# Two mixing layers with neighborhood attention, gated recurrence, Fourier mixing, dilated attention

A Trainium2 kernel in Tile, and a series of changes to it. Each change is traced through the code, then its result is given.

The kernel runs 2048 tokens of width 1024 through two layers: neighborhood attention (`Na`) and a chunked gated recurrence (`Ml`), then a Fourier branch (`Four`) and dilated attention (`Dil`). Operands of the projections and of both attentions are split into two F16 halves, the tensor engine forms the products in PSUM, and the vector, scalar and Pool engines do scaling, exponentials and the splits, while DMAs on the sync queue move and transpose data. Most SBUF working storage is one tile, `arena`, which the Python class `Arena` cuts into `Buf` and `Ring` pieces with `take` and `done`; small scratch and PSUM tiles come from pools with a fixed number of buffers per tag. `pipeline` builds a list of steps in which later stages trail by an offset, and `merge` interleaves several such lists, one whole callable at a time. The framework orders accesses to the same bytes in code order, so a piece of the arena is safe only while the Python bookkeeping gives it one owner.

## The inputs

The reference program's inputs, by name, type and shape:

~~~text
x: float32 [1, 2048, 1024]
c: float32 [1, 1024]
w_ada: float32 [1, 1024, 3072]
b_ada: float32 [1, 3072]
norm_w: float32 [1, 1024]
w_in: float32 [1, 1024, 4624]
b_in: float32 [1, 4624]
conv_w: float32 [1, 5, 1024]
conv_b: float32 [1, 1024]
rpb: float32 [1, 8, 15, 31]
ml_norm_w: float32 [1, 512]
w_out: float32 [1, 1024, 1024]
final_norm_w: float32 [1024]
norm_w_2: float32 [1024]
w_in_2: float32 [1024, 6144]
q_norm_w_2: float32 [24, 64]
k_norm_w_2: float32 [24, 64]
w_fourier_2: float32 [8, 64, 64]
w_out_2: float32 [1024, 1024]
~~~

## The kernel

This version passes the check below. Parts that the changes do not touch are left out, as marked.

~~~python
from contextlib import ExitStack
import numpy as np
import concourse.bass as bass
import concourse.tile as tile
from concourse import bass_isa, mybir
from concourse._compat import with_exitstack
F32 = mybir.dt.float32
F16 = mybir.dt.float16
BF = mybir.dt.bfloat16
I32 = mybir.dt.int32
AF = mybir.ActivationFunctionType
OP = mybir.AluOpType
AX = mybir.AxisListType
PSUM = bass.MemoryType.PSUM
T = 2048
D = 1024
NT = T // 128
KT = D // 128
EPS = 1e-6
BIG = 1e30
CFG = (1, 4, 16)
DBG = {}
MARKS = []
LAST = [None]
def merge(*streams):
    streams = [list(x) for x in streams if x]
    total = [sum(c for c, _ in x) or 1.0 for x in streams]
    done = [0.0] * len(streams)
    pos = [0] * len(streams)
    out = []
    while True:
        best = None
        for i, x in enumerate(streams):
            if pos[i] < len(x):
                f = (done[i] + 0.5 * x[pos[i]][0]) / total[i]
                if best is None or f < best[0]:
                    best = (f, i)
        if best is None:
            return out
        i = best[1]
        out.append(streams[i][pos[i]])
        done[i] += streams[i][pos[i]][0]
        pos[i] += 1
def pipeline(items, stages):
    out = []
    n = len(items)
    for k in range(n + max(o for o, _, _ in stages)):
        for o, c, st in stages:
            if 0 <= k - o < n:
                out.append((c, lambda st=st, it=items[k - o]: st(it)))
    return out
class Arena:
    def __init__(self, t, n):
        self.t, self.h = t, t.bitcast(F16)
        self.free = [(0, n)]
    def take(self, want, top=False):
        n = -(-want // 32) * 32
        fit = [i for i, (o, m) in enumerate(self.free) if m >= n]
        if not fit:
            raise MemoryError(f"{n} words, free {self.free}")
        i = fit[-1 if top else 0]
        o, m = self.free[i]
        if m == n:
            self.free.pop(i)
        else:
            self.free[i] = (o, m - n) if top else (o + n, m - n)
        return Buf(self, o + m - n if top else o, n, want)
# ... lines 68 to 76 left out
class Buf:
    def __init__(self, a, o, n, used=None):
        self.a, self.o, self.n = a, o, n
        self.t = a.t[:, o:o + (used or n)]
        self.h = a.h[:, 2 * o:2 * o + 2 * (used or n)]
    def done(self):
        self.a.give(self.o, self.n)
class Ring:
    def __init__(self, arena, n, words):
        self.all = arena.take(n * words)
        o = self.all.o
        self.b = [Buf(arena, o + i * words, words) for i in range(n)]
        self.i = -1
    def next(self):
        self.i += 1
        return self.b[self.i % len(self.b)]
    def done(self):
        self.all.done()
@with_exitstack
def tile_kernel(ctx: ExitStack, tc: tile.TileContext, A, out):
    nc = tc.nc
    pe, act, dve, pool, sp = nc.tensor, nc.scalar, nc.vector, nc.gpsimd, nc.sync
    big = ctx.enter_context(tc.tile_pool(name="big", bufs=1))
    sm = ctx.enter_context(tc.tile_pool(name="sm", bufs=4))
    dram = ctx.enter_context(tc.tile_pool(name="dram", bufs=1, space=bass.MemoryType.DRAM))
    wk = ctx.enter_context(tc.tile_pool(name="wk", bufs=2))
    psx = ctx.enter_context(ExitStack())
    ps = psx.enter_context(tc.tile_pool(name="ps1", bufs=1, space=PSUM))
    AW = 31552
    ar = Arena(big.tile([128, AW], F32, name="arena"), AW)
    HP = big.tile([128, 2, KT, T], F16, name="hp")
    def dbuf(name, shape, dt=F32):
        if name in DBG:
            return DBG[name]
        return dram.tile(shape, dt, name=name)
    vh_d = dbuf("vh_d", [T, 1024], F16)
    o_na = dbuf("o_na", [T, 512])
    y_d = dbuf("y_d", [T, D])
    v_ml = dbuf("v_ml", [T, 512])
    so_d = dbuf("so_d", [T, 512])
    sz_d = dbuf("sz_d", [T, 512])
    ub_d = dbuf("ub_d", [8, T])
    gate_d = dbuf("gate_d", [1, D])
    x2_d = dbuf("x2_d", [T, D])
    u_d = dbuf("u_d", [T, 512])
    f_d = dbuf("f_d", [T, 512])
    a_d = [dbuf(f"a_d{c}", [T, 4, 132]) for c in range(3)]
    npj = npt = 2
    def pj():
        return ps.tile([128, 512], F32, tag="pj", name="pj", bufs=npj)
    def p2():
        return ps.tile([128, 1024], F32, tag="s", name="s", bufs=2)
    def pt():
        return ps.tile([128, 512], F32, tag="pt", name="pt", bufs=npt)
    def st():
        return wk.tile([128, 512], F32, tag="st", name="st", bufs=4)
    def sq_dump():
        return st().bitcast(BF)
    def mm(o, l, r, first, last, **k):
        LAST[0] = pe.matmul(o, lhsT=l, rhs=r, start=first, stop=last, **k)
    def mark(s):
        MARKS.append((s, LAST[0].ins.name))
    def stt(o, a, s, b, op0, op1, e=None):
        (e or dve).scalar_tensor_tensor(o, a, s, b, op0=op0, op1=op1)
    def tt(o, a, b, op, e=None):
        (e or dve).tensor_tensor(out=o, in0=a, in1=b, op=op)
    def ts(o, a, s1, s2, op0, op1=None, e=None):
        if op1 is None:
            (e or dve).tensor_scalar(o, a, s1, None, op0=op0)
        else:
            (e or dve).tensor_scalar(o, a, s1, s2, op0=op0, op1=op1)
    def bcast(ap, n=128):
        return bass.AP(tensor=ap.tensor, offset=ap.offset, ap=[[0, n]] + [list(p) for p in ap.ap])
    def small(tag, n, bufs=2, dt=F32):
        return sm.tile([128, n], dt, tag=tag, name=tag, bufs=bufs)
    def tiles(ap):
        return ap.rearrange("(t p) c -> p t c", p=128)
    def const(name, shape, src):
        t = big.tile(shape, src.dtype, name=name)
        sp.dma_start(out=t, in_=src)
        return t
    def col8(name, src):
        return const(name, [128, src.shape[0] // 128], src.rearrange("(j p) -> p j", p=128))
    RC = 1.0 / (0.0703125 * 0.375)
# ... lines 161 to 188 left out
    class WUnit:
        def __init__(self, src, cols, uh, mult=None, rows=None):
            self.src, self.cols, self.uh, self.mult, self.rows = src, cols, uh, mult, rows
            self.n = sum(n for _, n in cols)
        def load(self):
            self.raw = ar.take(KT * self.n, True)
            self.rv = self.raw.t[:, :KT * self.n].rearrange("p (k n) -> p k n", n=self.n)
            v = self.src.rearrange("(k p) c -> p k c", p=128)
            o = 0
            for c0, n in self.cols:
                sp.dma_start(out=self.rv[:, :, o:o + n], in_=v[:, :, c0:c0 + n])
                o += n
        def prep(self):
            step = min(KT, max(1, 1024 // self.n))
            ch = [(k, min(KT, k + step)) for k in range(0, KT, step)]
            L = []
            def begin():
                self.am = small("am", 8)
# ... lines 207 to 260 left out
        def stream(self):
            return [(0.01, self.load), (8.0, lambda: None)] + self.prep()
        def now(self):
            self.load()
            run(self.prep())
        def done(self):
            self.pair.done()
    def run(L):
        for _, f in L:
            f()
    def mm_list(kind, a, w, c0, c1):
        L = []
# ... lines 273 to 285 left out
    def group(kind, a, w, evac, c0=0, c1=None, parts=3):
        box = {}
        L = []
# ... lines 289 to 302 left out
    def tok_groups(w, evac, c0=0, c1=None, ts_=range(NT)):
        L = []
# ... lines 305 to 307 left out
    def turn(dst, src):
        sp.dma_start_transpose(out=dst, in_=src)
    def put_h(t, hh):
        turn(HP.rearrange("p s k n -> p (s k) n")[:, :, 128 * t:128 * t + 128], hh.rearrange("p s c -> p (s c)"))
    w_in, b_in = A["w_in"], A["b_in"]
    ident = const("ident", [128, 128], A["ident"])
    xr = Ring(ar, 4, 1024)
    xt = {}
    def load_x(t):
        xt[t] = xr.next().t[:, :1024]
        sp.dma_start(out=xt[t], in_=A["x"][t * 128:(t + 1) * 128, :])
    ccol = col8("ccol", A["c"])
    for t in range(2):
        load_x(t)
    badb, nwb, ada = ar.take(2048), ar.take(1024), Ring(ar, 3, 2048)
    sp.dma_start(out=badb.t[:, :2048], in_=bcast(A["b_ada"][0:2048]))
    sp.dma_start(out=nwb.t[:, :1024], in_=bcast(A["norm_w"]))
    uh1 = big.tile([128, 1], F32, name="uh1")
    W = {}
# ... lines 327 to 343 left out
    ssq = big.tile([128, NT], F32, name="ssq")
    rx = big.tile([128, NT], F32, name="rx")
    def rows_pre(t):
        act.activation(sq_dump(), xt[t], AF.Square, accum_out=ssq[:, t:t + 1])
        rsqrt(rx[:, t:t + 1], ssq[:, t:t + 1], 1.0 / D, EPS)
    def rows_build(t):
        x = xt.pop(t)
        stt(x, x, rx[:, t:t + 1], arow, OP.mult, OP.mult)
        tt(x, x, brow_, OP.add)
        hh = hhr.next().h.rearrange("p (s c) -> p s c", s=2)
        act.activation(hh[:, 0], x, AF.Copy)
        tt(hh[:, 1], x, hh[:, 0], OP.subtract)
# ... lines 356 to 358 left out
    csil = big.tile([128, 8], F32, name="csil")
# ... lines 360 to 367 left out
    for k in range(KT):
        ad = ada.next().t
        sp.dma_start(out=ad[:, :2048], in_=A["w_ada"][k * 128:(k + 1) * 128, 0:2048])
        for j in range(4):
# ... lines 372 to 380 left out
    tt(brow_, msh, badb.t[:, 0:1024], OP.add)
    for b_ in (badb, nwb, ada):
        b_.done()
    ma, bd1, s1_ = small("ma", 2, 1), small("bd1", 1, 1), small("s1_", 1, 1)
    dve.tensor_reduce(out=ma[:, 0:1], in_=arow, axis=AX.X, op=OP.max, apply_absolute_value=True)
# ... lines 386 to 390 left out
    hb1 = big.tile([128, 1], F32, name="hb1")
    tt(hb1, ma[:, 0:1], ma[:, 1:2], OP.add)
    ts(hb1, hb1, 32.0 * 32.0, None, OP.mult)
    hhr = Ring(ar, 2, 1024)
    run(W["v"].prep())
    W["qk", 0].load()
    def brow(col):
        r = rows_.next().t
        sp.dma_start(out=r, in_=bcast(b_in[col:col + 256]))
        return r
    def v_evac(w, row, dst, c0):
        def f(t, p):
            s = st()[:, :w.n]
            stt(s, p, w.c, row, OP.mult, OP.add)
            sp.dma_start(out=dst[t * 128:(t + 1) * 128, c0:c0 + w.n], in_=s)
        return f
    LN = 14 * float(np.log(2.0))
    class Na:
        def __init__(self, p):
            self.p = p
# ... lines 411 to 432 left out
        def project(self, g):
            L = []
            for i in range(2):
                def evac(g, p, i=i):
                    s = st()
                    act.activation(s, p, AF.Identity, scale=self.c[:, i:i + 1], bias=self.b[:, i:i + 1])
                    d = (self.q, self.k)[i].h.rearrange("p (s t) -> p s t", s=2)
# ... lines 440 to 444 left out
        def load(self):
            def lv():
                self.v = ar.take(2048)
                self.V4 = self.v.h[:, :4096].rearrange("p (t h s d) -> p t h s d", t=NT, h=2, s=2)
                sp.dma_start(out=self.v.h[:, :4096].rearrange("p (t c) -> p t c", t=NT),
                             in_=tiles(vh_d)[:, :, 256 * self.p:256 * self.p + 256])
                self.bt = [ar.take(1600) for _ in range(2)]
                rp = A["rpb"]
                for h in range(2):
                    Tt = self.bt[h].t[:, :1024].rearrange("p (s k) -> p s k", k=64)
                    for u in range(2):
                        sp.dma_start(out=Tt[64 * u:64 * u + 64], in_=rp[2 * self.p + h, :, 1 - u:17 - u, :])
            def bias(h):
                Tt = self.bt[h].t[:, :1024].rearrange("p (s k) -> p s k", k=64)
                T2 = self.bt[h].t[:, 1024:1600].rearrange("p (s k) -> p s k", k=64)
                for a in range(0, 16, 8):
                    b = Tt[:, a:a + 8]
                    tt(b, b, namask[:, None, :].to_broadcast([128, 8, 64]), OP.add)
                    ts(b, b, self.f, None, OP.mult)
                pool.tensor_copy(out=T2, in_=Tt[:, 3:12])
                pool.memset(T2[0:64, 8:9], -BIG)
                pool.memset(T2[64:128, 0:1], -BIG)
            return [(1.0, lv), (1.0, lambda: None), (1.0, lambda: bias(0)), (1.0, lambda: bias(1))]
        def steps(self):
            S = {}
            def geo(i):
                r = 2 * i
                R0 = min(max(r - 4, 0), 24)
                inner = 4 <= r <= 26
                return R0, (9 if inner else 8) * 64, inner, R0 - r + 7
            q = self.q.h.rearrange("p (s t) -> p s t", s=2)
            kk = self.k.h.rearrange("p (s t) -> p s t", s=2)
            def a(i):
                R0, n, inner, c = geo(i)
                sp_ = [p2(), p2()]
                for x, y in ((0, 0), (0, 1), (1, 0)):
                    for n0, n1 in ((0, 512), (512, n)):
                        if n1 <= n0:
                            continue
                        for h in range(2):
                            hs = slice(64 * h, 64 * h + 64)
                            mm(sp_[h][:, n0:n1], q[hs, x, 128 * i:128 * i + 128],
                               kk[hs, y, 64 * R0 + n0:64 * R0 + n1], x + y == 0, x == 1)
                for h in range(2):
                    sc, nm, sm_ = scr.next().t, small("nm", 2, 6), small("sme", 1, 8)
                    b = self.bt[h].t
                    bb = b[:, 1024:1600] if inner else b[:, 64 * c:64 * c + 512]
                    dve.tensor_tensor_reduce(out=sc[:, :n], in0=sp_[h][:, :n], in1=bb, op0=OP.add, op1=OP.min,
                                             accum_out=nm[:, 0:1], scale=self.nu, scalar=3e38)
                    ts(nm[:, 1:2], nm[:, 0:1], LN, None, OP.add)
                    act.activation(sc[:, :n], sc[:, :n], AF.Exp, scale=-1.0, bias=nm[:, 1:2], accum_out=sm_)
                    Q = phr.next().h.rearrange("p (s n) -> p s n", s=2)
                    act.activation(Q[:, 0, :n], sc[:, :n], AF.Copy)
                    tt(Q[:, 1, :n], sc[:, :n], Q[:, 0, :n], OP.subtract)
                    PT = ptr.next().h.rearrange("p (x n) -> p x n", n=128)
                    turn(PT, Q.rearrange("p s n -> p (s n)"))
                    S[i, h] = (PT, sm_)
            def c(h):
                def f(i):
                    R0, n, inner, cc = geo(i)
                    PT, sm_ = S.pop((i, h))
                    o = pt()
                    nt = -(-n // 128)
                    for t in range(nt):
                        kp = min(128, n - 128 * t)
                        for x, y in ((0, 0), (0, 1), (1, 0)):
                            mm(o[:, 0:64], PT[0:kp, 5 * x + t, :], self.V4[0:kp, R0 // 2 + t, h, y],
                               t + x + y == 0, t == nt - 1 and x == 1)
                    rs = small("rs", 1, 4)
                    dve.reciprocal(rs, sm_)
                    if h == 0:
                        S["o", i] = wk.tile([128, 134], F32, tag="o2", name="os", bufs=4)
                    os_ = S["o", i]
                    ts(os_[:, 64 * h:64 * h + 64], o[:, 0:64], rs, nvu, OP.mult, OP.mult)
                    if h == 1:
                        sp.dma_start(out=o_na[128 * i:128 * i + 128, 128 * self.p:128 * self.p + 128],
                                     in_=os_[:, 0:128])
                return f
            return pipeline(list(range(NT)), [(0, 1450, a), (2, 440, c(0)), (2, 440, c(1))])
        def done(self):
            for s in [self.q, self.k, self.v] + self.bt:
                s.done()
    na = [Na(p) for p in range(4)]
    rvb = ar.take(512)
    rv = rvb.t
    sp.dma_start(out=rv, in_=bcast(b_in[1024:1536]))
    nvs, nvu, nvb = (big.tile([128, 1], F32, name=n_) for n_ in ("nvs", "nvu", "nvb"))
    dve.tensor_reduce(out=nvb, in_=rv, axis=AX.X, op=OP.max, apply_absolute_value=True)
    stt(nvb, W["v"].mx, hb1, nvb, OP.mult, OP.add)
    pow2(nvb, nvs, nvu, 14, 1.0)
    def vev(t, p):
        s = st()
        stt(s, p, W["v"].c, rv, OP.mult, OP.add)
        s3 = s.rearrange("p (h d) -> p h d", h=8)
        o = st().bitcast(F16).rearrange("p (h s d) -> p h s d", h=8, s=2)
        act.activation(o[:, :, 0], s3, AF.Copy, scale=nvs)
        stt(o[:, :, 1], s3, nvs, o[:, :, 0], OP.mult, OP.subtract)
        sp.dma_start(out=vh_d[t * 128:(t + 1) * 128, :].rearrange("p (h s d) -> p h s d", h=8, s=2), in_=o)
    L = []
# ... lines 544 to 547 left out
    first = []
    for t in range(NT):
        def nxt(t=t):
            if t + 2 < NT:
                rows_build(t + 2)
            if t + 4 < NT:
                rows_pre(t + 4)
        first.append((1.0, nxt))
        first += group("tok", t, W["v"], vev)
        if t == 2:
            first += W["qk", 0].prep() + [(1.0, na[0].pre)]
        if t % 4 == 3:
            first += na[0].project(t // 4)
    run(first[:len(first) * 2 // 3])
    late = first[len(first) * 2 // 3:]
    run(merge(late, W["qk", 1].stream()))
    W["v"].done()
    for b_ in (rvb, xr, hhr, arb, brb):
        b_.done()
    mark("na")
    scr, phr, ptr = Ring(ar, 3, 576), Ring(ar, 2, 640), Ring(ar, 6, 640)
    for b_ in phr.b:
        pool.memset(b_.h.rearrange("p (s n) -> p s n", s=2)[:, :, 512:640], 0.0)
    run(na[0].load())
    def gate_groups():
        def pre():
            pool.memset(G, 0.0)
            sp.dma_start(out=grow, in_=bcast(b_in[4608:4624]))
            sp.dma_start(out=cmask, in_=A["cmask"])
        def evac(t, p):
            stt(G[:, 16 * t:16 * t + 16], p, W["g"].c, grow, OP.mult, OP.add)
        L = [(1.0, pre)]
        for t in range(NT):
            L += group("tok", t, W["g"], evac, parts=1)
        return L
    def mv_groups(i):
        box = {}
        def evac(t, p):
            if "r" not in box:
                box["r"] = v_evac(W["mv", i], brow(3072 + 256 * i), v_ml, 256 * i)
            box["r"](t, p)
        return tok_groups(W["mv", i], evac) + [(1.0, W["mv", i].done)]
    for p in range(4):
# ... lines 591 to 600 left out
        else:
            rows_ = Ring(ar, 2, 256)
            gate_b = ar.take(1024)
            gate = gate_b.t
# ... lines 605 to 607 left out
                def load():
                    for k, g_ in enumerate(gs):
                        c0 = 2048 + 512 * i
                        sp.dma_start(out=g_.t, in_=A["w_ada"][128 * k:128 * k + 128, c0:c0 + 512])
# ... lines 612 to 627 left out
    mark("ml0")
    for b_ in (scr, phr, ptr):
        b_.done()
    scr, ptr = Ring(ar, 4, 516), Ring(ar, 2, 512)
    gsl = ar.take(1200)
    ubr, cnb = Ring(ar, 2, 512), ar.take(516)
    G = gsl.t[:, 0:288]
    COL = gsl.t[:, 288:800].rearrange("p (q n h d) -> p q n h d", q=4, n=NT, h=4)
    DEC = gsl.t[:, 800:928].rearrange("p (d h n) -> p d h n", d=2, h=4)
    cmask = gsl.t[:, 928:1184].rearrange("p (d n) -> p d n", d=2)
    grow = gsl.t[:, 1184:1200]
    class Ml:
        def __init__(self, h):
            self.h = h
        def project(self):
            w, h = W["mq", self.h], self.h
            L = []
            def pre():
# ... lines 646 to 649 left out
                self.cw = sm.tile([128, 2, 6], F32, tag="cw", name="cw", bufs=2)
# ... lines 651 to 667 left out
        def conv(self, i, g):
            r = self.qk[i].t
            c = self.cw[:, i]
            z = st()
            ts(z, r[:, 512 * g:512 * g + 512], c[:, 0:1], c[:, 5:6], OP.mult, OP.add)
            for j in range(1, 5):
                stt(z, r[:, 512 * g + j:512 * g + j + 512], c[:, j:j + 1], z, OP.mult, OP.add)
            th = st()
            act.activation(th, z, AF.Tanh)
            stt(r[:, 512 * g:512 * g + 512], th, 1.0, z, OP.add, OP.mult)
        def tr(self):
            L = []
# ... lines 680 to 685 left out
            def f(g):
                p = pt()
                for j in range(4):
                    c0 = 128 * (4 * g + j)
# ... lines 690 to 694 left out
        def steps(self):
# ... lines 696 to 698 left out
            S = {}
            box = {}
            def load_ub(m):
                b = ubr.next().t.rearrange("p (d t) -> p d t", d=2)
                sp.dma_start(out=b[:, 0], in_=bcast(ub_d[h, 256 * m:256 * m + 256]))
                sp.dma_start(out=b[:, 1], in_=bcast(ub_d[4 + h, T - 256 * m - 256:T - 256 * m]))
                box[m] = b
            def a(n):
                ch = (n, NT - 1 - n)
                if n % 2 == 0:
                    if n == 0:
                        load_ub(0)
                    if n // 2 < 7:
                        load_ub(n // 2 + 1)
                s = pt()
                for d in range(2):
                    c0 = 128 * ch[d]
                    mm(s[:, 128 * d:128 * d + 128], k[:, c0:c0 + 128], q[:, c0:c0 + 128], True, True)
                buf = scr.next().t
                E = buf[:, 0:256].rearrange("p (d t) -> p d t", d=2)
                i = n % 2
                v = box[n // 2][:, 0, 128 * i:128 * i + 128]
                ub = bass.AP(tensor=v.tensor, offset=v.offset, ap=[list(v.ap[0]), [256 + 128 * (1 - 2 * i), 2], [1, 128]])
                tt(E, ub, cmask, OP.add)
                for d in range(2):
                    act.activation(E[:, d], E[:, d], AF.Exp, bias=col(1, n, h, d))
                PT = ptr.next().t
                Am = PT[:, 0:256].rearrange("p (d t) -> p d t", d=2)
                kw = PT[:, 256:512].rearrange("p (d t) -> p d t", d=2)
                stt(Am, s[:, 0:256].rearrange("p (d t) -> p d t", d=2), dsc, E, OP.mult, OP.mult)
                if n < NT - 1:
                    for d in range(2):
                        last = E[:, d, 127:128] if d == 0 else E[:, d, 0:1]
                        act.activation(kw[:, d], kt[:, 128 * ch[d]:128 * ch[d] + 128], AF.Copy, scale=last)
                S[n] = (Am, kw, buf)
            def b(n):
# ... lines 735 to 737 left out
                X = buf[:, 256:514].rearrange("p (d e) -> p d e", d=2)
# ... lines 739 to 773 left out
            def fin():
                for s_ in self.qk + [self.kt, self.v]:
                    s_.done()
            return pipeline(list(range(NT)), [(0, 440, a), (1, 1320, b)]) + [(1.0, fin)]
        def post(self):
            h, L, box = self.h, [], {}
            cs = slice(128 * h, 128 * h + 128)
            def first(g):
                if g == 0:
# ... lines 783 to 785 left out
                    ts(box["wr"], box["wr"], 0.5, None, OP.mult)
                so = st()
                sp.dma_start(out=so.rearrange("p (t c) -> p t c", t=4), in_=tiles(so_d)[:, 4 * g:4 * g + 4, cs])
                hm = self.hm.t[:, 512 * g:512 * g + 512]
# ... lines 790 to 801 left out
            def second(g):
                sz = st()
                s3 = sz.rearrange("p (t c) -> p t c", t=4)
                sp.dma_start(out=s3, in_=tiles(sz_d)[:, 4 * g:4 * g + 4, cs])
# ... lines 806 to 817 left out
    def col(qty, n, h, d):
        return COL[:, qty, n, h, d:d + 1]
    def gate_rows():
        L = []
        Z = {}
# ... lines 823 to 835 left out
        def v(nm):
            return Z[nm].t[0:64, :2048]
# ... lines 838 to 870 left out
        def dec():
            p = pt()
            src = v("f").rearrange("p (n l) -> p n l", l=128)[:, :, 127]
            for d in range(2):
# ... lines 875 to 880 left out
        def cols(qi, nm):
# ... lines 882 to 888 left out
            dve.tensor_copy(out=rv_, in_=p[:, 512:576])
            pp = pt()
            mm(pp[:, 0:64], anti, rv_, True, True)
            dve.tensor_copy(out=COL[:, qi, :, :, 1], in_=pp[:, 0:64].rearrange("p (n h) -> p n h", h=4))
# ... lines 893 to 899 left out
    def gate_tanh(key, col0, dst, full):
        def one(i):
            box = {}
            w = W[key, i]
            def evac(t, p):
                if "r" not in box:
                    box["r"] = brow(col0 + 256 * i)
                z = st()
                stt(z[:, 0:256], p, w.c, box["r"], OP.mult, OP.add)
                act.activation(z[:, 256:512], z[:, 0:256], AF.Tanh, scale=0.5)
# ... lines 910 to 916 left out
    def na_gate(i):
        box = {}
        w = W["nz", i]
        def evac(t, p):
            if t == 0:
                box["r"] = brow(1536 + 256 * i)
            sl = slice(128 * t, 128 * t + 128)
            z, o = st(), rows2.next().t
            sp.dma_start(out=o, in_=o_na[sl, 256 * i:256 * i + 256])
            stt(z[:, 0:256], p, w.c, box["r"], OP.mult, OP.add)
# ... lines 927 to 944 left out
    ]
    rows2 = Ring(ar, 2, 256)
    for h in range(4):
        others = [plan[h]]
# ... lines 949 to 951 left out
        run(merge(ml[h].steps(), *others))
    for b in (gsl, ubr, cnb, scr, ptr, rows_, rows2):
        b.done()
    mark("p10prep")
# ... lines 956 to 959 left out
    nw2a = big.tile([128, 8], F32, name="nw2a")
    stt(nw2a, nw2, -1.0, nw2, OP.mult, OP.max)
    def unit2(cols):
        return WUnit(w2, cols, UH2, rows=(nw2, nw2a))
    class Mix:
        def __init__(self, ws, yy, yt):
            self.ws, self.yy, self.yt = ws, yy, yt
            self.S = {}
            self.wc = small("mixc", len(ws), 1)
            for i, w in enumerate(ws):
                dve.tensor_copy(out=self.wc[:, i:i + 1], in_=w.c)
        def split(self, t, y):
            am, s, u = small("yam", 1), small("ys", 1, 3), small("yu", 1, 4)
            dve.tensor_reduce(out=am, in_=y, axis=AX.X, op=OP.max, apply_absolute_value=True)
            pow2(am, s, u, 14)
            yy = self.yy.next().h.rearrange("p (s c) -> p s c", s=2)
            act.activation(yy[:, 0], y, AF.Copy, scale=s)
            stt(yy[:, 1], y, s, yy[:, 0], OP.mult, OP.subtract)
            yt = self.yt.next().h.rearrange("p (s k n) -> p s k n", s=2, k=KT)
            turn(yt.rearrange("p s k n -> p (s k) n"), yy.rearrange("p s c -> p (s c)"))
            c = small("yc", len(self.ws), 4)
# ... lines 981 to 1001 left out
    mark("p10")
    xr, yr = Ring(ar, 5, 1024), Ring(ar, 2, 1024)
    yyr, ytr, hhr = Ring(ar, 1, 1024), Ring(ar, 2, 1024), Ring(ar, 1, 1024)
    mix = Mix(wo, yyr, ytr)
    X = {}
    def res(ap, e):
        return ap[128 * e:128 * e + 128]
    def o_loady(t):
        y = yr.next().t[:, :1024]
        sp.dma_start(out=y, in_=res(y_d, t))
        X[t] = y
    def o_split(t):
        mix.split(t, X.pop(t))
    def o_loadx(t):
        X[t] = xr.next().t[:, :1024]
        sp.dma_start(out=X[t], in_=res(A["x"], t))
    eps2 = big.tile([128, 2], F32, name="eps2")
    dve.memset(eps2[:, 0:1], EPS * RC * RC)
    dve.memset(eps2[:, 1:2], EPS * RC * RC * UH2 * UH2)
    def o_norm(t):
# ... lines 1022 to 1032 left out
        if t:
            x = X.pop(t - 1)
            hh = hhr.next().h.rearrange("p (s c) -> p s c", s=2)
            act.activation(hh[:, 0], x, AF.Copy, scale=r[:, 1:2])
            stt(hh[:, 1], x, r[:, 1:2], hh[:, 0], OP.mult, OP.subtract)
            put_h(t - 1, hh)
    def u_evac(t, p):
        s = st()
        act.activation(s, p, AF.Copy, scale=wu.c)
        sp.dma_start(out=res(u_d, t), in_=s)
    def u_group(t):
        run(group("tok", t, wu, u_evac))
    run(pipeline(list(range(NT)), [
        (0, 1, o_loady), (2, 1, o_loadx), (1, 1, o_split), (5, 1, u_group),
        (2, 1, lambda t: mix.mul(t, 0, X[t])), (2, 1, lambda t: mix.mul(t, 1, X[t])), (2, 1, o_norm),
        (3, 1, lambda t: o_norm(NT) if t == NT - 1 else None)]))
    for w in wo + [wu]:
        w.done()
    for r in (xr, yr, yyr, ytr, hhr, fnb):
        r.done()
    mark("four")
    qk4r, ops, ub0 = Ring(ar, 2, 1024), Ring(ar, 1, 1280), ar.take(7936)
    phr, ptr = Ring(ar, 2, 512), Ring(ar, 4, 512)
    uw = []
    for i in range(12):
        c, p = divmod(i, 4)
        o = 512 * c + 128 * p
        uw.append(unit2([(1024 + o, 128), (2560 + o, 128), (4096 + o, 128)]))
    uw[0].load()
    KS, VS = 2.0 ** 11, 2.0 ** -20
    C1, C2, C3 = (float(np.cos(2 * np.pi * j / 16)) for j in (1, 2, 3))
    ftb = ar.take(2944)
    sp.dma_start(out=ftb.t, in_=A["ftab"])
    def ftab(k1):
        if k1 in (0, 8):
            return ftb.t[:, 16 * k1:16 * k1 + 128]
        return ftb.t[:, 256 + 384 * (k1 - 1):256 + 384 * k1]
    ABs = ar.take(1024)
    AA = ABs.t[:, 0:512].rearrange("p (c n) -> p c n", n=128)
    BB = ABs.t[:, 512:1024].rearrange("p (c n) -> p c n", n=128)
    pool.memset(ABs.t, 0.0)
    ab = ar.take(512)
    cs_t = ab.t[:, 0:256]
    sp.dma_start(out=cs_t, in_=A["dft64"])
    wf = ab.t[:, 256:512].rearrange("p (t d) -> p t d", d=64)
    sp.dma_start(out=wf, in_=A["w_fourier_2"].rearrange("(t p) d -> p t d", p=128))
    for ct in range(4):
        p = pt()
        mm(p[:, 0:64], cs_t[:, 0:128], wf[:, ct], True, True)
        mm(p[:, 64:128], cs_t[:, 128:256], wf[:, ct], True, True)
        for g in range(2):
            gs_ = slice(64 * g, 64 * g + 64)
            dve.tensor_copy(out=AA[gs_, ct, 64 * g:64 * g + 64], in_=p[gs_, 0:64])
            ts(BB[gs_, ct, 64 * g:64 * g + 64], p[gs_, 64:128], -1.0, None, OP.mult)
    ab.done()
    run(uw[0].prep())
    psx.close()
    ps = psx.enter_context(tc.tile_pool(name="ps2", bufs=1, space=PSUM))
    npj, npt = 2, 2
    def p1():
        return ps.tile([128, 512], F32, tag="s1", name="s1", bufs=4)
    class Four:
        def __init__(self, ct):
            self.ct = ct
        def steps(self):
            ct = self.ct
            Ls = []
            B = {}
            def blk(x, j0, j1=None):
                return x[:, 128 * j0:128 * (j0 + 1 if j1 is None else j1)]
            def load():
                self.U = ar.take(2048)
                B["U"] = self.U.t
                sp.dma_start(out=self.U.t.rearrange("p (t c) -> p t c", t=NT),
                             in_=tiles(u_d)[:, :, 128 * ct:128 * ct + 128])
            Ls.append((1, load))
            def s1():
                self.G = ar.take(2048)
                B["G"] = self.G.t
                U, G_ = B["U"], B["G"]
                tt(blk(G_, 0, 8), blk(U, 0, 8), blk(U, 8, 16), OP.add)
                tt(blk(U, 8, 16), blk(U, 0, 8), blk(U, 8, 16), OP.subtract)
            Ls.append((1000, s1))
            def s2():
                U, G_ = B["U"], B["G"]
# ... lines 1118 to 1131 left out
            def s3():
                U, G_ = B["U"], B["G"]
# ... lines 1134 to 1150 left out
            def s3b():
                U, G_ = B["U"], B["G"]
# ... lines 1153 to 1167 left out
            def s4(k1):
                G_ = B["G"]
# ... lines 1170 to 1197 left out
            def s5(g):
                p = pt()
                for i in range(4):
                    c0 = 512 * g + 128 * i
                    o = p[:, 128 * i:128 * i + 128]
                    mm(o, self.X.t[:, c0:c0 + 128], AA[:, ct], True, False)
                    mm(o, self.Y.t[:, c0:c0 + 128], BB[:, ct], False, True)
                f = st()
                act.activation(f, p, AF.Copy)
                sp.dma_start(out=tiles(f_d[512 * g:512 * g + 512, 128 * ct:128 * ct + 128]),
# ... lines 1208 to 1214 left out
    class Dil:
        def __init__(self, i):
            self.i = i
            self.c, self.p = divmod(i, 4)
            self.r = CFG[self.c]
            self.L = T // self.r
            self.nb = self.L // 128
        def project(self):
            w = uw[self.i]
            Ls = []
            S = {}
# ... lines 1226 to 1256 left out
            def evac(n, t, p):
                j = n % 4
                if j == 0:
                    S["qk"] = qk4r.next().t[:, :1024].rearrange("p (j c) -> p j c", j=4)
                    S["ss"] = small("ss16", 16)
                act.activation(S["qk"][:, j], p[:, 0:256], AF.Copy, scale=w.c)
                sq = st()[:, 0:256]
                act.activation(sq, p[:, 0:256], AF.Square, scale=w.c)
                v = p[:, 256:384].rearrange("p (h d) -> p h d", h=2)
# ... lines 1266 to 1282 left out
            def split_q(c):
                q = S["qk", c][0][:, :, 0:128].rearrange("p j (h d) -> p j h d", d=64)
                S["o", c] = o = ops.next().h
                oq = o[:, 0:1024].rearrange("p (h j x d) -> p j h x d", h=2, j=4, x=2)
                for h in range(2):
# ... lines 1288 to 1319 left out
        def steps(self):
            r, L, nb = self.r, self.L, self.nb
            nw = 1 if nb == 1 else 2
            W_ = 128 * nw
            items = [(e, i) for e in range(r) for i in range(nb)]
            S = {}
            bs = self.b[:, :(128 if nb == 1 else 512)]
            def key_tiles(e, i):
                if nb == 1:
                    return [e]
                return [e * nb, e * nb + nb - 1] if i == 0 else [e * nb + i - 1, e * nb + i]
            def span(it, x, hs=slice(0, 128)):
                a = key_tiles(*it)
                if len(a) == 1:
                    return self.K[hs, a[0], x, :]
                return self.K[hs, a[0]:a[1] + 1:a[1] - a[0], x, :]
            def query(it, h, hs=slice(0, 128)):
                q0 = it[0] * self.Lq + 128 * it[1]
                return self.Q[hs, h, q0:q0 + 128]
            def a(it):
                s = [p1()[:, 0:W_] for _ in range(2)]
                o = wk.tile([128, 134], F32, tag="o2", name="o2", bufs=4)
                P = st()
                for h in range(2):
                    sv = s[h]
                    if nw == 2:
                        sv = sv.rearrange("p (t n) -> p t n", t=2)
                    mm(sv, query(it, h), span(it, h), True, False)
                    hs = slice(64 * h, 64 * h + 64)
                    mm(sv, query(it, h, hs), span(it, 2, hs), False, True)
                var = 256 if nb > 1 and it[1] == 0 else 0
                for h in range(2):
                    co = W_ * h
                    dve.tensor_tensor_reduce(out=P[:, co:co + W_], in0=s[h], in1=bs[:, var:var + W_],
                                             op0=OP.add, op1=OP.min, accum_out=o[:, 130 + h:131 + h],
                                             scale=self.un[:, h:h + 1], scalar=3e38)
                ts(o[:, 132:134], o[:, 130:132], LN, None, OP.add)
                for h in range(2):
                    co = W_ * h
                    act.activation(P[:, co:co + W_], P[:, co:co + W_], AF.Exp, scale=-1.0,
                                   bias=o[:, 132 + h:133 + h], accum_out=o[:, 128 + h:129 + h])
                Q = phr.next().h[:, :4 * W_].rearrange("p (s n) -> p s n", s=2)
                dve.tensor_copy(out=Q[:, 0], in_=P[:, :2 * W_])
                tt(Q[:, 1], P[:, :2 * W_], Q[:, 0], OP.subtract, pool)
                PT = ptr.next().h[:, :4 * W_].rearrange("p (x n) -> p x n", n=128)
                turn(PT, Q.rearrange("p s n -> p (s n)"))
                S[it] = (PT.rearrange("p (s h j) n -> p s h j n", s=2, h=2), o)
            def c(it):
                e, i = it
                PT, o = S.pop(it)
                p = pt()
                kt = key_tiles(*it)
                for h in range(2):
                    ov = p[:, 64 * h:64 * h + 64]
                    for j, t in enumerate(kt):
                        for x, y in ((0, 0), (0, 1), (1, 0)):
                            mm(ov, PT[:, x, h, j], self.V4[:, t, h, y], j + x + y == 0, j == nw - 1 and x == 1)
                act.activation(o[:, 0:128], p[:, 0:128], AF.Copy, scale=self.vu)
                dst = a_d[self.c].rearrange("(l e) u c -> e l u c", e=r)[e, :, self.p, :]
                if nb == 1:
                    sp.dma_start(out=dst, in_=o[:, 0:132])
                elif i == 0:
                    sp.dma_start(out=dst[L - 64:L], in_=o[0:64, 0:132])
                    sp.dma_start(out=dst[0:64], in_=o[64:128, 0:132])
                else:
                    sp.dma_start(out=dst[128 * i - 64:128 * i + 64], in_=o[:, 0:132])
            return pipeline(items, [(0, 218 * nw, a), (3, 176 * nw, c)])
        def done(self):
            self.S.done()
    wgf = [unit2([(512 + 256 * i, 256)]) for i in range(2)]
    wga = [unit2([(5632 + 256 * i, 256)]) for i in range(2)]
    prev = None
    for i in range(12):
        mark(f"unit{i}")
        un = Dil(i)
        proj = un.project()
        if i == 0:
            fs = []
            for ct in range(4):
                fs += Four(ct).steps()
            fs += [(1.0, ftb.done), (1.0, ABs.done), (500.0, uw[1].load), (10000.0, lambda: None)]
            fs += [(500.0, f) for _, f in uw[1].prep()]
            run(merge(proj, fs))
        else:
            nx = uw[i + 1].stream() if i < 11 else wgf[0].stream()
            run(merge(prev.steps(), merge(proj, nx)))
            prev.done()
# ... lines 1407 to 1411 left out
    def silu2(w, p):
        z = st()
        act.activation(z[:, 0:256], p, AF.Copy, scale=w.c)
        act.activation(z[:, 256:512], z[:, 0:256], AF.Tanh, scale=0.5)
        stt(z[:, 0:256], z[:, 256:512], 1.0, z[:, 0:256], OP.add, OP.mult)
        return z[:, 0:256]
    ffr = Ring(ar, 3, 256)
    def gf(i):
        cs = slice(256 * i, 256 * i + 256)
        def load(t):
            G2[t] = ffr.next().t
            sp.dma_start(out=G2[t], in_=f_d[128 * t:128 * t + 128, cs])
        def evac(t, p):
            s = G2.pop(t)
            z = silu2(wgf[i], p)
            stt(s, z, 0.5, s, OP.mult, OP.mult)
            sp.dma_start(out=y_d[128 * t:128 * t + 128, cs], in_=s)
        L = []
        for t in range(NT):
            L.append((1.0, lambda t=t: load(t)))
            L += group("tok", t, wgf[i], evac)
        return L + [(1.0, wgf[i].done)]
    run(merge(prev.steps(), merge(gf(0), wgf[1].stream()) + merge(gf(1), wga[0].stream())))
    prev.done()
    for b_ in (phr, ptr):
        b_.done()
    ffr.done()
    wga[1].now()
    mark("fin")
    wo2 = [WUnit(A["w_out_2"], [(512 * i, 512)], None) for i in range(2)]
    for w in wo2:
        w.now()
    xr, yr = Ring(ar, 3, 1024), Ring(ar, 2, 1024)
    a3r = Ring(ar, 2, 1584)
    yyr, ytr = Ring(ar, 1, 1024), Ring(ar, 2, 1024)
    mix = Mix(wo2, yyr, ytr)
    A3 = {}
    def f_load(t):
        sl = slice(128 * t, 128 * t + 128)
        x, y = xr.next().t, yr.next().t
        a3 = a3r.next().t.rearrange("p (c u n) -> p c u n", c=3, u=4)
        for c in range(3):
            sp.dma_start(out=a3[:, c], in_=a_d[c][sl])
        sp.dma_start(out=y[:, 0:512], in_=y_d[sl, 0:512])
        sp.dma_start(out=x, in_=x2_d[sl, :])
        X[t] = (x, y)
        A3[t] = a3
    def f_merge(t):
        a3 = A3[t]
        nm, ss = a3[:, :, :, 130:132], a3[:, :, :, 128:130]
        M = sm.tile([128, 4, 2], F32, tag="M", name="M", bufs=2)
        w = sm.tile([128, 3, 4, 2], F32, tag="mw", name="mw", bufs=2)
        d = sm.tile([128, 3, 4, 2], F32, tag="md", name="md", bufs=2)
# ... lines 1465 to 1488 left out
    def f_split(t):
        mix.split(t, X[t][1])
    def f_out(t):
        x, y = X.pop(t)
        sp.dma_start(out=out[128 * t:128 * t + 128, :], in_=x)
    f_load(0)
    run(pipeline(list(range(NT)), [
        (0, 1, lambda t: f_load(t + 1) if t + 1 < NT else None), (0, 1, f_merge), (0, 1, ga_group),
        (0, 1, f_split),
# ... lines 1498 to 1512 left out
    def band(rel):
        return np.where(np.abs(rel) <= 64, -np.abs(rel), -BIG)
# ... lines 1515 to 1521 left out
    def ang(k1, kk):
        return 2 * np.pi * ((n2 * (k1 + 16 * kk)) % 2048) / 2048.0
# ... lines 1524 to 1539 left out
def _layout(inputs):
# ... lines 1541 to 1556 left out
    a.update(_tables())
    return {k: np.ascontiguousarray(v) for k, v in a.items()}
def kernel(**inputs):
    import concourse.bacc as _bacc
    import concourse.tile as _tile
    from concourse.bass_utils import run_bass_kernel_spmd as _run
    nc = _bacc.Bacc("TRN2", target_bir_lowering=False, num_devices=1)
    arrays, args = {}, {}
    for name, a in _layout(inputs).items():
        arrays[f"in_{name}_dram"] = a
        args[name] = nc.dram_tensor(f"in_{name}_dram", a.shape, mybir.dt.from_np(a.dtype), kind="ExternalInput").ap()
    o = nc.dram_tensor("out_0_dram", (T, D), F32, kind="ExternalOutput").ap()
# ... lines 1569 to 1573 left out
~~~

## The check

Each version is built for the chip and then run in the instruction-level simulator with its race detector on. The run must end, and the outputs must be finite and agree with the reference within bounds. A version can fail by a data race (a PSUM bank conflict among them), a semaphore race, a deadlock, NaN or inf, wrong values, a read of memory that it has not written, or a refusal by the build. The simulator fills memory that was never written with NaN and refuses most reads of bytes that still belong to an earlier tile. Tile gives a tile its slot at its first write; tiles of one tag take their slots in the order in which the code first writes them, while other ready work may be reordered; a deadlock over slots is found when the kernel is built.

## Change 1, to the kernel above

~~~diff
--- before.py
+++ after.py
@@ -1339,7 +1339,7 @@
             def a(it):
                 s = [p1()[:, 0:W_] for _ in range(2)]
                 o = wk.tile([128, 134], F32, tag="o2", name="o2", bufs=4)
-                P = st()
+                P = scr.next().t
                 for h in range(2):
                     sv = s[h]
                     if nw == 2:
~~~

The change makes `P` in `Dil.steps` a buffer from the `scr` ring instead of an `st` tile. Two things are to be checked: whether the arena words behind `scr` belong to that ring alone while `Dil.steps` runs, and whether each `scr` buffer is wide enough for the `2 * W_` columns that `a` writes into `P`.

`scr` was last bound after `mark("ml0")` by `scr, ptr = Ring(ar, 4, 516), Ring(ar, 2, 512)`. The loop over `(gsl, ubr, cnb, scr, ptr, rows_, rows2)` then calls `done()`, which runs `self.a.give(self.o, self.n)`, while the four `Buf` objects in `scr.b` keep their old offsets. `take` hands out the first range that fits, or with `top`, as in the weight loads, the last. After `mark("four")`, `qk4r`, `ops`, `ub0`, `phr` and `ptr` take 2048 + 1280 + 7936 + 1024 + 2048 = 14336 words, and each weight load of a `uw` unit takes 8 * 384 = 3072 more. The words behind `P` went back to the free list, so they belong to whichever later take received them.

The width is enough: 516 columns against `2 * W_`, which is at most 512.

Everything lies in the single tile `arena`, so overlapping accesses are kept in code order and no race arises. Order does not protect contents. Each `a` stores scores, then exponentials up to 2^14, over data that the merged steps still need. Such fp32 words, read as F16 halves, can have the bit pattern of NaN or inf, and, scaled into an F16 split, can leave the F16 range; nonfinite values then enter the arena.

Verdict: it produces NaN or inf.

Result: the version produced NaN or inf.

~~~text
NonfiniteError: arena_69 has 233 nonfinite elements, 0.7110595703125%
~~~

## Change 2, to the kernel above

~~~diff
--- before.py
+++ after.py
@@ -1088,9 +1088,9 @@
     run(uw[0].prep())
     psx.close()
     ps = psx.enter_context(tc.tile_pool(name="ps2", bufs=1, space=PSUM))
-    npj, npt = 2, 2
+    npj = 3
     def p1():
-        return ps.tile([128, 512], F32, tag="s1", name="s1", bufs=4)
+        return ps.tile([128, 512], F32, tag="s1", name="s1", bufs=3)
     class Four:
         def __init__(self, ct):
             self.ct = ct
~~~

The change gives tag `pj` three buffers and tag `s1` three instead of four in the `ps2` pool, and no longer assigns `npt` there. Two things are to be checked: whether the `pj`, `s1` and `pt` tiles together fit the eight PSUM banks of `ps2`, and whether no step of `Four` or `Dil` needs more than three `s1` tiles held at once.

A 512-column F32 tile is 2048 bytes, which the Trainium skill's PSUM page gives as one of eight banks. `pt()` reads `npt` from the enclosing function, where `npj = npt = 2` has set it, so `pt` keeps two buffers. `ps2` then needs three `pj`, three `s1` and two `pt`: 3 + 3 + 2 = 8 banks, and `psx.close()` has ended `ps1` before.

The printed call of `p1` is in `a` of `Dil.steps`, which makes two tiles; `s5` of `Four` uses `pt()`. Each `s[h]` gets two matmuls and is last read by `tensor_tensor_reduce` in the same `a`, so two tiles are held in code order. With three slots, the next `a` puts `s[0]` in the third and `s[1]` in the slot of the earlier `s[0]`. That tile's reader stands earlier in the code and waits for no later `s1` tile, so no circle forms. The 64-row matmuls of the two heads thus meet in one bank only with that vector read between them.

Verdict: it passes the check.

Result: the version passed the check.

## Change 3, to the kernel above

~~~diff
--- before.py
+++ after.py
@@ -102,7 +102,7 @@
     wk = ctx.enter_context(tc.tile_pool(name="wk", bufs=2))
     psx = ctx.enter_context(ExitStack())
     ps = psx.enter_context(tc.tile_pool(name="ps1", bufs=1, space=PSUM))
-    AW = 31552
+    AW = 32064
     ar = Arena(big.tile([128, AW], F32, name="arena"), AW)
     HP = big.tile([128, 2, KT, T], F16, name="hp")
     def dbuf(name, shape, dt=F32):
@@ -129,7 +129,7 @@
     def pt():
         return ps.tile([128, 512], F32, tag="pt", name="pt", bufs=npt)
     def st():
-        return wk.tile([128, 512], F32, tag="st", name="st", bufs=4)
+        return wk.tile([128, 512], F32, tag="st", name="st", bufs=3)
     def sq_dump():
         return st().bitcast(BF)
     def mm(o, l, r, first, last, **k):
@@ -520,7 +520,7 @@
                         sp.dma_start(out=o_na[128 * i:128 * i + 128, 128 * self.p:128 * self.p + 128],
                                      in_=os_[:, 0:128])
                 return f
-            return pipeline(list(range(NT)), [(0, 1450, a), (2, 440, c(0)), (2, 440, c(1))])
+            return pipeline(list(range(NT)), [(0, 1450, a), (1, 440, c(0)), (1, 440, c(1))])
         def done(self):
             for s in [self.q, self.k, self.v] + self.bt:
                 s.done()
@@ -565,7 +565,7 @@
     for b_ in (rvb, xr, hhr, arb, brb):
         b_.done()
     mark("na")
-    scr, phr, ptr = Ring(ar, 3, 576), Ring(ar, 2, 640), Ring(ar, 6, 640)
+    scr, phr, ptr = Ring(ar, 4, 576), Ring(ar, 3, 640), Ring(ar, 4, 640)
     for b_ in phr.b:
         pool.memset(b_.h.rearrange("p (s n) -> p s n", s=2)[:, :, 512:640], 0.0)
     run(na[0].load())
@@ -1052,7 +1052,7 @@
         r.done()
     mark("four")
     qk4r, ops, ub0 = Ring(ar, 2, 1024), Ring(ar, 1, 1280), ar.take(7936)
-    phr, ptr = Ring(ar, 2, 512), Ring(ar, 4, 512)
+    scr, phr, ptr = Ring(ar, 2, 512), Ring(ar, 2, 512), Ring(ar, 3, 512)
     uw = []
     for i in range(12):
         c, p = divmod(i, 4)
@@ -1339,7 +1339,7 @@
             def a(it):
                 s = [p1()[:, 0:W_] for _ in range(2)]
                 o = wk.tile([128, 134], F32, tag="o2", name="o2", bufs=4)
-                P = st()
+                P = scr.next().t
                 for h in range(2):
                     sv = s[h]
                     if nw == 2:
@@ -1383,7 +1383,7 @@
                     sp.dma_start(out=dst[0:64], in_=o[64:128, 0:132])
                 else:
                     sp.dma_start(out=dst[128 * i - 64:128 * i + 64], in_=o[:, 0:132])
-            return pipeline(items, [(0, 218 * nw, a), (3, 176 * nw, c)])
+            return pipeline(items, [(0, 218 * nw, a), (2, 176 * nw, c)])
         def done(self):
             self.S.done()
     wgf = [unit2([(512 + 256 * i, 256)]) for i in range(2)]
@@ -1433,7 +1433,7 @@
         return L + [(1.0, wgf[i].done)]
     run(merge(prev.steps(), merge(gf(0), wgf[1].stream()) + merge(gf(1), wga[0].stream())))
     prev.done()
-    for b_ in (phr, ptr):
+    for b_ in (scr, phr, ptr):
         b_.done()
     ffr.done()
     wga[1].now()
~~~

The change moves one `st` buffer's space into the arena, gives `Dil.steps` a `scr` ring for `P`, resizes the attention rings and shortens both pipeline offsets. Two things are to be checked: whether `ptr` has a buffer for every `PT` written but not yet read by `c` in `Na` and `Dil`, and whether no code needs more than three `st` tiles held at once.

In `Na.steps` each `a` takes two `ptr` buffers, one per head. `pipeline` runs `a` on item k, then both `c` stages on item k - 1, so at most 2 + 2 = 4 `PT` are unread. `a` on item k + 1 reuses the pair those stages have just read, and the ring has four. In `Dil.steps` each `a` takes one, and `c` runs on item k - 2 after `a` on item k. Unread are items k - 2, k - 1 and k: three, the size of that ring. `sc`, `Q` and `P` have their last reads inside their own `a`.

`P` no longer comes from `st`. The printed users hold two tiles at most, `s` and `o` in `vev`, `z` and `th` in `conv`, and `merge` interleaves whole callables, so three slots serve them.

The space balances. One `st` buffer is 512 words, and `AW` grows by 512. The `Na` rings shrink from 6848 to 6784 words, the `Dil` rings grow from 3072 to 3584. `P` needs at most 2 * 256 = 512 columns, one `scr` buffer.

Verdict: it passes the check.

Result: the version passed the check.

## Change 4, on top of change 3

~~~diff
--- before.py
+++ after.py
@@ -121,13 +121,13 @@
     u_d = dbuf("u_d", [T, 512])
     f_d = dbuf("f_d", [T, 512])
     a_d = [dbuf(f"a_d{c}", [T, 4, 132]) for c in range(3)]
-    npj = npt = 2
+    npj = 2
     def pj():
         return ps.tile([128, 512], F32, tag="pj", name="pj", bufs=npj)
     def p2():
         return ps.tile([128, 1024], F32, tag="s", name="s", bufs=2)
     def pt():
-        return ps.tile([128, 512], F32, tag="pt", name="pt", bufs=npt)
+        return ps.tile([128, 512], F32, tag="pt", name="pt", bufs=2)
     def st():
         return wk.tile([128, 512], F32, tag="st", name="st", bufs=3)
     def sq_dump():
@@ -1088,9 +1088,9 @@
     run(uw[0].prep())
     psx.close()
     ps = psx.enter_context(tc.tile_pool(name="ps2", bufs=1, space=PSUM))
-    npj, npt = 2, 2
+    npj = 3
     def p1():
-        return ps.tile([128, 512], F32, tag="s1", name="s1", bufs=4)
+        return ps.tile([128, 512], F32, tag="s1", name="s1", bufs=3)
     class Four:
         def __init__(self, ct):
             self.ct = ct
~~~

The change fixes `pt` at two buffers, removes `npt`, and in `ps2` gives `pj` three buffers and `s1` three. Two things are to be checked: whether every step that calls `p1` can complete with three `s1` slots, two of them taken by each `a` of `Dil.steps`, and whether `pj`, `s1` and `pt` together fit the eight PSUM banks.

The printed call of `p1` is `s = [p1()[:, 0:W_] for _ in range(2)]`. Each of the two tiles is first written by `mm(sv, query(it, h), span(it, h), True, False)` and last read by `dve.tensor_tensor_reduce`, which writes `P`, a buffer of `scr`, and needs no further `s1` tile. Numbering the slots 0 to 2, one `a` uses 0 and 1, the next 2 and 0, the next 1 and 2. Every reused slot waits only for accesses that stand earlier in the code, the last of them a vector read, so each step completes. The two heads, whose second matmuls start at partitions 0 and 64, write separate tiles and therefore separate banks within a step.

`pj`, `s1` and `pt` tiles are 512 F32 columns, 2 KiB, one bank each by the Trainium skill's PSUM page. `ps1` holds two `pj`, two `s` of 1024 columns and two `pt`: 2 + 4 + 2 = 8. After `psx.close()`, `pj()` reads `npj = 3` when it is called, and `ps2` holds 3 + 3 + 2 = 8 of the eight banks.

Verdict: it passes the check.

Result: the version passed the check.
